# A change to a kernel

A Trainium2 kernel in Tile for eight cores. Each change is traced through the code before it is run; then its result is given, and at the end why.

## The inputs

From the reference program:

~~~python
D_MODEL = 1024
BATCH = 1
SEQ = 512
DEPTH = 1
MIX_WIDTH = D_MODEL
SSM_WIDTH = MIX_WIDTH // 2
ATTN_WIDTH = MIX_WIDTH - SSM_WIDTH
SSM_GROUP = 16
SSM_GROUPS = SSM_WIDTH // SSM_GROUP
SSM_STATE = 64
HEAD_DIM = 64
N_HEADS = ATTN_WIDTH // HEAD_DIM
IDX_HEADS = 8
IDX_DIM = 64
TOPK_MAX = 256
QBLOCK = 32
NUM_BUCKETS = 32
MAX_DISTANCE = 128
EPS = 1e-6
DT_MIN = 1e-3
DT_MAX = 1e-1
SPLITS = (SSM_WIDTH, SSM_WIDTH, ATTN_WIDTH, ATTN_WIDTH, ATTN_WIDTH, ATTN_WIDTH,
          IDX_HEADS * IDX_DIM, IDX_DIM, IDX_HEADS)
IN_WIDTH = 2 * SSM_WIDTH + 4 * ATTN_WIDTH + IDX_HEADS * IDX_DIM + IDX_DIM + IDX_HEADS
kernel_name = "hybrid_s5_dsa_parallel_heads"
~~~

The reference program's inputs, by name, type and shape, before any split over the cores:

~~~text
x: bfloat16 [1, 512, 1024]
c: bfloat16 [1, 1024]
rel_bias: bfloat16 [32, 8]
norm_g: bfloat16 [1, 1024]
w_ada: bfloat16 [1, 1024, 3072]
b_ada: bfloat16 [1, 3072]
w_in: bfloat16 [1, 1024, 3656]
q_gain: bfloat16 [1, 64]
k_gain: bfloat16 [1, 64]
a_re: bfloat16 [1, 32, 64]
a_im: bfloat16 [1, 32, 64]
log_dt: bfloat16 [1, 32]
b_re: bfloat16 [1, 32, 64, 16]
b_im: bfloat16 [1, 32, 64, 16]
c_re: bfloat16 [1, 32, 16, 64]
c_im: bfloat16 [1, 32, 16, 64]
d_skip: bfloat16 [1, 512]
w_glu: bfloat16 [1, 512, 512]
b_glu: bfloat16 [1, 512]
w_out: bfloat16 [1, 1024, 1024]
~~~

## The kernel

This version passes the check below. Parts that the changes do not touch are left out, as marked.

~~~python
import math
import ml_dtypes
import numpy as np
from concourse import bass, mybir
F32 = mybir.dt.float32
BF = mybir.dt.bfloat16
A = mybir.ActivationFunctionType
O = mybir.AluOpType
X = mybir.AxisListType.X
MESH = ("core_a", "core_b", "hbm")
GROUPS = [list(range(8))]
NEG = -1e30
MAGIC = 12582912.0
def input_shard_spec():
    return {
        "w_ada": (None, None, MESH),
        "b_ada": (None, MESH),
        "a_re": (None, MESH, None),
        "a_im": (None, MESH, None),
        "log_dt": (None, MESH),
        "b_re": (None, MESH, None, None),
        "b_im": (None, MESH, None, None),
# ... lines 23 to 48 left out
def kernel(tc, ins, outs):
# ... lines 50 to 59 left out
    pidv = v.partition_id()
    with (
# ... lines 62 to 67 left out
        tc.tile_pool(name="dr", bufs=1, space=bass.MemoryType.DRAM) as dr,
        tc.manual_schedule(),
    ):
        def T(shape, dt, name):
            return sb.tile(shape, dt, name=name)
        def P(shape, dt, name):
            return pp.tile(shape, dt, name=name, tag="p")
        wz = T([128, 512], BF, "wz")
        v.memset(wz[:], 0.0)
        zt = pz.tile([128, 512], F32, name="zt")
        warm = zt[0:64, 384:512]
        def keep_warm(n, cols=128):
            for _ in range(n):
                t.matmul(warm[:, 0:cols], wz[:, 0:64], wz[:, 0:cols], start=True, stop=True)
# ... lines 82 to 97 left out
        OH = T([33, 1024], BF, "OH")
        idf = T([128, 128], F32, "idf")
# ... lines 100 to 105 left out
        wA = T([128, 8, 136], BF, "wA")
        wB = T([128, 8, 128], BF, "wB")
        wR = T([128, 8, 256], BF, "wR")
        wr = w_in.rearrange("(k p) n -> p k n", p=128)
        def wcol(base):
            return wr[:, :, bass.ds(pid * 64 + base, 64)]
# ... lines 112 to 116 left out
        crl = T([32, 128], BF, "crl")
        cil = T([32, 128], BF, "cil")
        dsk = T([128, 2], BF, "dsk")
        rb = T([33, 8], BF, "rb")
# ... lines 121 to 129 left out
        def bcast(pairs, kind, waits):
            r = slots.pop(0)
            n = 0
            for o_, i_ in pairs:
                if kind == "ag":
                    n += cc.remote_dma_broadcast_einops(o_, i_, remote_sem=r, repeat="R p f -> S p R f")
                else:
                    n += cc.remote_dma_broadcast_einops(o_, i_, remote_sem=r, rearrange="R p S f -> S p R f")
            cc.wait_inc(r, n, acquire=waits)
        def sl(ap):
            return ap.rearrange("p (S f) -> p S f", S=8)
# ... lines 141 to 158 left out
        idb = cb[:, 0:128]
# ... lines 160 to 176 left out
        CL = T([128, 2, 2, 8, 32], BF, "CL")
# ... lines 178 to 210 left out
        NA = 9 + 128
        cyc = T([128, 2, 2, NA], F32, "cyc")
        cyr = T([128, 2, 2, NA], F32, "cyr")
        xT = T([128, 8, 512], BF, "xT")
        pts = [pl.tile([128, 4, 256], BF, name="pt", tag=f"L{kk}") for kk in range(4)]
        def xpose(i):
            for k in range(8):
                t.transpose(pts[i // 2 * 2 + k // 4][:, k % 4, 128 * (i % 2) : 128 * (i % 2) + 128], xs[:, i, 128 * k : 128 * k + 128], idb)
# ... lines 219 to 267 left out
        v.tensor_tensor(fr[:], fr[:], ft[:], O.subtract)
        v.tensor_scalar(fr4[:], fr[:], 4.0, None, O.mult)
        v.tensor_scalar(ft4[:], fr4[:], MAGIC, MAGIC, O.add, O.subtract)
        v.tensor_tensor(fr4[:], fr4[:], ft4[:], O.subtract)
        def xt_evac(kk, half):
            c = slice(256 * half, 256 * half + 256)
            (s.copy if kk else v.tensor_copy)(xT[:, 4 * kk : 4 * kk + 4, c], pts[2 * half + kk][:])
        xpose(0)
        xoT = T([128, 8, 2, 64], BF, "xoT")
        pxo = P([128, 4, 128], BF, "pxo")
        for i in range(4):
            t.transpose(pxo[:, i, :], xo[:, 128 * i : 128 * i + 128], idb)
        xpose(1)
        mv = T([128, 24], F32, "mv")
        s8 = T([128, 8], F32, "s8")
        shl = T([128, 8, 2], BF, "shl")
        msq = T([128, 8, 2], BF, "msq")
        v.tensor_copy(msq[:, :, 0], mall[:, :, 3])
        v.tensor_copy(mv[:].rearrange("p (r j) -> p r j", r=8), mall[:, :, 0:3])
        v.tensor_tensor(msq[:, :, 1], mall[:, :, 3], msq[:, :, 0], O.subtract)
        v.scalar_tensor_tensor(s8[:], mv[:, 8:16], 1.0, gb[:, 0:8], O.add, O.mult)
        v.tensor_copy(shl[:, :, 0], mv[:, 0:8])
        v.tensor_tensor(shl[:, :, 1], mv[:, 0:8], shl[:, :, 0], O.subtract)
        pms = P([128, 512], F32, "pms")
        for r in range(8):
            for hl in range(2):
                t.matmul(pms[:, 64 * r : 64 * r + 64], msq[:, r, hl : hl + 1].to_broadcast([128, 128]), id2b[:], start=hl == 0, stop=hl == 1)
        xt_evac(0, 0)
        v.tensor_tensor(lr[:], are[:], dtt[:], O.mult)
        for q in range(2):
            v.tensor_scalar(mag[:, q, :], jv, lr[:, q : q + 1], None, O.mult)
            v.tensor_scalar(cyc[:, q, 0, 0:9], jv, fr[:, q : q + 1], None, O.mult)
            v.tensor_scalar(cyc[:, q, 0, 9:NA], iom, fr4[:, q : q + 1], None, O.mult)
        v.tensor_scalar(cyc[:, :, 1, :], cyc[:, :, 0, :], 0.25, None, O.add)
        v.tensor_scalar(cyr[:], cyc[:], MAGIC, MAGIC, O.add, O.subtract)
        xpose(2)
        keep_warm(10)
        lnm = T([128, 512], F32, "lnm")
        s.activation(lnm[:], pms[:], A.Ln, scale=1.0 / 1024, bias=epsc[:])
        ivr = T([2, 512], F32, "ivr")
        s.activation(ivr[:], lnm[0:2, :], A.Exp, scale=0.5)
        xt_evac(1, 0)
        ivh = T([2, 512], BF, "ivh")
        s.copy(ivh[:], ivr[:])
        rsb = T([128, 512], F32, "rsb")
        s.activation(rsb[:], lnm[:], A.Exp, scale=-0.5)
        ivl = T([2, 512], BF, "ivl")
        iv2 = T([1, 512], F32, "iv2")
        s.activation(mag[:], mag[:], A.Exp)
        tri = T([128, 2, 2, NA], F32, "tri")
        s.preload_act_table_set("silu_and_others")
        ftab = dr.tile([8, 1024], BF, name="ftab")
        fsb = T([8, 1024], BF, "fsb")
        bst = T([128, 4, 512], BF, "bst")
        def window(row, nrows):
            base = ftab[row : row + 1, bass.ds(448 - pid * 64, 512)]
            return bass.AP(base.tensor, base.offset, [[1, 64], [2048, nrows], [1, 512]], runtime_checks=base.runtime_checks,
                           dep_tracking_offset=ftab[row : row + 1, 0:512].offset)
        wAh = T([128, 8, 136], BF, "wAh")
        wAl = T([128, 8, 136], BF, "wAl")
        wBh = T([128, 8, 128], BF, "wBh")
        wBl = T([128, 8, 128], BF, "wBl")
        wRs = T([128, 8, 256], BF, "wRs")
        def lo_part(w, hi, lo, k):
            v.scalar_tensor_tensor(lo[:, k, :], w[:, k, :], s8[:, k : k + 1], hi[:, k, :], O.mult, O.subtract)
        def brow_mm(w, n):
            pb = P([2, n], F32, "pb")
            for k in range(8):
                t.matmul(pb[:], shl[:, k, :], w[:, k, :], start=k == 0, stop=k == 7)
            return pb
        def brow_split(pb, n, name):
            bh = T([2, n], BF, name + "h")
            bl = T([2, n], BF, name + "l")
            v.tensor_copy(bh[:], pb[:])
            v.tensor_tensor(bl[:], pb[:], bh[:], O.subtract)
            return bh, bl
        def proj(ps, hi, lo, k):
            t.matmul(ps, hi[:, k, 0:128], xT[:, k, :], start=k == 0, stop=False)
            t.matmul(ps, lo[:, k, 0:128], xT[:, k, :], start=False, stop=False)
        def hi_pool(w, hi, k):
            g.tensor_scalar(hi[:, k, :], w[:, k, :], s8[:, k : k + 1], 1.0, O.mult, O.mult)
        pbA = brow_mm(wA, 136)
        for k in range(5):
            hi_pool(wA, wAh, k)
        psA2 = [pl.tile([128, 512], F32, name="psA", tag=f"L{half}") for half in range(2)]
        psA = [p_[:, 0:256] for p_ in psA2]
        def projA(k, half):
            for w in (wAh, wAl):
                t.matmul(psA[half], w[:, k, 0:128], xT[:, k, 256 * half : 256 * half + 256], start=k == 0 and w is wAh, stop=False)
        pbB = None
        for k in range(8):
            if k >= 5:
                v.tensor_scalar(wAh[:, k, :], wA[:, k, :], s8[:, k : k + 1], None, O.mult)
            lo_part(wA, wAh, wAl, k)
            projA(k, 0)
            if k == 4:
                xpose(3)
            if k == 6:
                xt_evac(0, 1)
        xt_evac(1, 1)
        for k in range(4):
            hi_pool(wB, wBh, k)
        g.tensor_tensor(ivl[:], ivr[:], ivh[:], O.subtract)
        for k in range(4, 8):
            hi_pool(wB, wBh, k)
        g.tensor_tensor(cyc[:], cyc[:], cyr[:], O.subtract)
        s.activation(tri[:], cyc[:], A.Sin, scale=6.283185)
        s.preload_act_table_set("natural_log_exp_and_others")
        for h in range(2):
            s.copy(xoT[:, 4 * h : 4 * h + 4, :, :],
                   pxo[:, :, 64 * h : 64 * h + 64].rearrange("p i (o q) -> p i o q", o=1).to_broadcast([128, 4, 2, 64]))
        bAh, bAl = brow_split(pbA, 136, "bA")
        pbB = brow_mm(wB, 128)
        for k in range(8):
            projA(k, 1)
        for half in range(2):
            c = slice(256 * half, 256 * half + 256)
            t.matmul(psA[half], bAh[:, 0:128], ivh[:, c], start=False, stop=False)
            t.matmul(psA[half], bAl[:, 0:128], ivh[:, c], start=False, stop=False)
            t.matmul(psA[half], bAh[:, 0:128], ivl[:, c], start=False, stop=True)
        qih = T([64, 512], BF, "qih")
        qil = T([64, 512], BF, "qil")
        kis = T([128, 512], BF, "kis")
        kih = T([128, 512], BF, "kih")
        lo_part(wB, wBh, wBl, 0)
        lo_part(wB, wBh, wBl, 1)
        lo_part(wB, wBh, wBl, 2)
        lo_part(wB, wBh, wBl, 3)
        for k in range(4, 8):
            lo_part(wB, wBh, wBl, k)
        for half in range(2):
            c = slice(256 * half, 256 * half + 256)
            s.copy(qih[:, c], psA[half][0:64, :])
            v.tensor_tensor(qil[:, c], psA[half][0:64, :], qih[:, c], O.subtract)
        bcast([(ist[0:64], sl(qih[:])), (ist[64:128], sl(qih[:])), (ilo[0:64], sl(qil[:])), (ilo[64:128], sl(qil[:]))], "a2a", [ist[:], ilo[:]])
        for half in range(2):
            c = slice(256 * half, 256 * half + 256)
            s.copy(kih[64:128, c], psA[half][64:128, :])
        for half in range(2):
            c = slice(256 * half, 256 * half + 256)
            v.tensor_tensor(kis[64:128, c], psA[half][64:128, :], kih[64:128, c], O.subtract)
            s.copy(kis[0:64, c], psA[half][64:128, :])
        v.tensor_copy(wg[64:128, 0, 0:2], kis[64:128, 0:2])
        ivo = T([2, 2, 2, 64], BF, "ivo")
        for d in range(2):
            v.tensor_copy(ivo[:, 0, d, :], ivh[:, bass.ds(pidv * 64, 64)])
            v.tensor_copy(ivo[:, 1, d, :], ivl[:, bass.ds(pidv * 64, 64)])
        rsP = T([128, 128], F32, "rsP")
        for k in range(4):
            s.activation(wRs[:, 2 * k + 1, :], wR[:, 2 * k + 1, :], A.Copy, scale=s8[:, 2 * k + 1 : 2 * k + 2])
        rsH = T([128, 256], F32, "rsH")
        lam = T([128, 2, 2, 9], F32, "lam")
        for i in range(2):
            g.tensor_tensor(lam[:, :, i, :], mag[:], tri[:, :, i, 0:9], O.mult)
        for h in range(2):
            g.tensor_copy(rsH[64 * h : 64 * h + 64, :], rsb[64 * h : 64 * h + 64, 256 * h : 256 * h + 256])
        for k in range(4):
            hi_pool(wR, wRs, 2 * k)
        psB = pl.tile([128, 512], F32, name="psB", tag="L3")
        pwq = P([128, 8], F32, "pwq")
        ivo_h = ivo[:, 0].rearrange("p o q -> p (o q)")
        ivo_l = ivo[:, 1].rearrange("p o q -> p (o q)")
        wq = T([128, 4], F32, "wq")
        dw = T([128, 4, 64], F32, "dw")
        for k in range(8):
            proj(psB[:], wBh, wBl, k)
            if k == 4:
                for kk in range(8):
                    for hl in (wAh, wAl):
                        t.matmul(pwq[:], xoT[:, kk].rearrange("p o q -> p (o q)"), hl[:, kk, 128:136], start=kk == 0 and hl is wAh, stop=False)
                t.matmul(pwq[:], ivo_h, bAh[:, 128:136], start=False, stop=False)
                t.matmul(pwq[:], ivo_h, bAl[:, 128:136], start=False, stop=False)
                t.matmul(pwq[:], ivo_l, bAh[:, 128:136], start=False, stop=True)
        bBh, bBl = brow_split(pbB, 128, "bB")
        v.tensor_copy(wq[0:64, :], pwq[0:64, 0::2])
        v.tensor_copy(wq[64:128, :], pwq[64:128, 1::2])
        for hp in range(4):
            v.tensor_scalar(dw[:, hp, :], id2[:], wq[:, hp : hp + 1], None, O.mult)
        t.matmul(psB[:], bBh[:], ivh[:], start=False, stop=False)
        t.matmul(psB[:], bBl[:], ivh[:], start=False, stop=False)
        t.matmul(psB[:], bBh[:], ivl[:], start=False, stop=True)
        sqB = T([128, 512], F32, "sqB")
        s.activation(sqB[:], psB[:], A.Square)
        s.activation(iv2[:], ivr[0:1, :], A.Square)
        lmn = T([128, 2, 9], F32, "lmn")
        nr = T([128, 2], F32, "nr")
        kre = T([128, 2], F32, "kre")
        kim = T([128, 2], F32, "kim")
        v.tensor_tensor(tm[:], are[:], are[:], O.mult)
        v.tensor_tensor(tm2[:], aim[:], aim[:], O.mult)
        v.tensor_tensor(den[:], tm[:], tm2[:], O.add)
        v.reciprocal(den[:], den[:])
        v.tensor_scalar(lmn[:], lam[:, :, 1, :], -1.0, None, O.mult)
        v.tensor_scalar(nr[:], lam[:, :, 1, 1], 1.0, None, O.subtract)
        v.tensor_tensor(tm[:], lam[:, :, 0, 1], aim[:], O.mult)
        v.tensor_tensor(kim[:], lam[:, :, 0, 1], are[:], O.mult)
        v.tensor_tensor(kre[:], nr[:], are[:], O.mult)
        v.tensor_tensor(tm2[:], nr[:], aim[:], O.mult)
        v.tensor_tensor(kre[:], kre[:], tm[:], O.add)
        v.tensor_tensor(kim[:], kim[:], tm2[:], O.subtract)
        v.tensor_tensor(kre[:], kre[:], den[:], O.mult)
        v.tensor_tensor(kim[:], kim[:], den[:], O.mult)
        def b3(ap, n):
            return ap.rearrange("p (q o) -> p q o", o=1).to_broadcast([128, 2, n])
# ... lines 472 to 478 left out
        g.tensor_tensor(t17[:], bre[:], b3(kim[:], 16), O.mult)
        g.tensor_tensor(Bre[:], Bre[:], t16[:], O.subtract)
        g.tensor_tensor(Bim[:], Bim[:], t17[:], O.add)
        def cb5(ap, n):
            return ap.rearrange("p (o c) -> p o c", o=1).to_broadcast([128, n, 16])
        def lb(src, lo_, n):
            return src[:, lo_ : lo_ + n].rearrange("p (j o) -> p j o", o=1).to_broadcast([128, n, 16])
        def powers(e, q, dst, j0, nj, blk0, x_re, x_im):
            for part in range(2):
                ta = sb.tile([128, 5, 16], F32, name="ta", tag=f"ta{e is g}", bufs=2)
                tb = sb.tile([128, 5, 16], F32, name="tb", tag=f"tb{e is g}", bufs=2)
# ... lines 490 to 492 left out
                e.tensor_tensor(tb[:, 0:nj, :], lb(lam[:, q, 0], j0, nj), cb5(a2, nj), O.mult)
                op = O.add if (part == 1 and dst is Gd) else O.subtract
                for h2 in range(2):
                    r_ = slice(64 * h2, 64 * h2 + 64)
# ... lines 497 to 501 left out
        for h in range(2):
            t.matmul(psS[64 * h : 64 * h + 64, :], J2[0:64, 0:64], cst[:, 256 * h : 256 * h + 256], start=True, stop=False)
        rls = []
        def diag(hp, last=False):
            for h in range(2):
                t.matmul(psS[64 * h : 64 * h + 64, :], dw[:, hp, :], rls[hp][:, 256 * h : 256 * h + 256], start=False, stop=last)
        for hp in range(4):
            pr = pl.tile([128, 512], F32, name="pr", tag=f"L{(2, 0, 1, 2)[hp]}")
            for lo in range(2):
                for h2 in range(2):
                    h = 2 * hp + h2
                    o_ = pr[64 * h2 : 64 * h2 + 64, :]
                    if lo == 0:
                        t.matmul(o_, ist[:, h, :], kis[:], start=True, stop=False)
                    else:
                        t.matmul(o_, ilo[:, h, :], kis[:], start=False, stop=True)
            rl = sb.tile([128, 512], F32, name="rl", tag="rl", bufs=4)
            rls.append(rl)
            if hp % 2 == 0:
                s.activation(rl[:], pr[:], A.Relu)
            else:
                v.tensor_scalar(rl[:], pr[:], 0.0, None, O.max)
            if hp >= 1:
                diag(hp - 1)
        diag(3, True)
        sco = T([128, 256], F32, "sco")
        scw = T([128, 256], F32, "scw")
        v.tensor_tensor(sco[:], psS, rsH[:], O.mult)
        hlB = T([128, 2, 512], BF, "hlB")
        inv = T([128, 512], F32, "inv")
        qn = T([128, 512], F32, "qn")
        gsc = T([128, 1], F32, "gsc")
        vloc = T([128, 4, 64], BF, "vloc")
        WT = T([128, 2, 2, 128], BF, "WT")
# ... lines 536 to 539 left out
        G_ = T([128, 2, 2, 128], F32, "G_")
# ... lines 541 to 544 left out
        ysn = T([128, 2, 2, 128], F32, "ysn")
        Tm = T([128, 2, 128], BF, "Tm")
        dskf = T([128, 2], F32, "dskf")
        gbc = T([128, 512], F32, "gbc")
        ps = {}
        pLs = []
        fills = {}
        gaps = []
        def trig(q, i):
            return tri[:, q, i, 9:NA].rearrange("p (o m) -> p o m", o=1).to_broadcast([128, 2, 128])
        def at(r):
            def deco(f):
                fills.setdefault(r, []).append(f)
                return f
            return deco
        pbR = brow_mm(wR, 256)
        bRh, bRl = brow_split(pbR, 256, "bR")
        pct = P([128, 2, 32], BF, "pct")
        t.transpose(pct[:, 0, :], crl[:], idb[0:32, 0:32])
        t.transpose(pct[:, 1, :], cil[:], idb[0:32, 0:32])
        Ct = T([128, 2, 2, 16], F32, "Ct")
        s.copy(Ct[:].rearrange("p r q c -> p r (q c)"), pct[:])
        ps["q"] = P([128, 512], F32, "pq")
        t.matmul(ps["q"][:], c64[:], iv2[:], start=True, stop=False)
        t.matmul(ps["q"][:], blk1[:], sqB[:], start=False, stop=True)
        s.activation(inv[:], ps["q"][:], A.Ln, scale=1.0 / 64)
        s.activation(inv[:], inv[:], A.Exp, scale=-0.5)
        s.preload_act_table_set("gelu_apprx_tanh_and_others")
        for j in range(4):
            s.copy(rsP[32 * j : 32 * j + 32, :], rsb[32 * j : 32 * j + 32, j::4])
        for n in range(2):
            pf = P([8, 512], F32, "pf")
            t.matmul(pf[:], rb[:], OH[:, 512 * n : 512 * n + 512], start=True, stop=True)
            s.copy(fsb[:, 512 * n : 512 * n + 512], pf[:])
        rsc = T([128, 4], F32, "rsc")
        prc = P([128, 4], F32, "prc")
        for i in range(4):
            t.matmul(prc[:, i : i + 1], rsb[0:1, 128 * i : 128 * i + 128], one1[:], start=True, stop=True)
        s.copy(rsc[:], prc[:])
        sp.dma_start(out=wg[:], in_=ins["w_glu"][0].rearrange("(q p) n -> p q n", p=128))
        wor = ins["w_out"][0].rearrange("(k p) n -> p k n", p=128)
        sp.dma_start(out=wo[:, 0:2, :], in_=wor[:, 0:2, :])
        sp.dma_start(out=ftab[0:8, :], in_=fsb[:])
        sp.dma_start(out=wo[:, 2:4, :], in_=wor[:, 2:4, :])
        for h2 in range(2):
            sp.dma_start(out=bst[64 * h2 : 64 * h2 + 64, :, :], in_=window(h2, 4))
        for i in range(2, 4):
            sp.dma_start(out=wo[:, 2 * i : 2 * i + 2, :], in_=wor[:, 2 * i : 2 * i + 2, :])
        U = T([128, 2, 128], BF, "U")
        psU = P([128, 2, 128], F32, "psU")
        for q in range(2):
            c0 = 192 + 32 * q
            for k in range(9):
                for j in range(4):
                    o_ = psU[32 * j : 32 * j + 32, q, :]
                    if k < 8:
                        t.matmul(o_, wRs[:, k, c0 : c0 + 32], xT[:, k, j::4], start=k == 0, stop=False, tile_position=(0, 32 * j))
                    else:
                        t.matmul(o_, bRh[:, c0 : c0 + 32], ivh[:, j::4], start=False, stop=True, tile_position=(0, 32 * j))
        v.tensor_scalar(gsc[0:64, :], gn[0:64, :], 0.125, None, O.mult)
        v.tensor_copy(gsc[64:128, :], gn[64:128, :])
        psV = P([128, 4, 64], F32, "psV")
        for i in range(4):
            for k in range(8):
                t.matmul(psV[:, i, :], xT[:, k, 128 * i : 128 * i + 128], wRs[:, k, 0:64], start=k == 0, stop=False)
            t.matmul(psV[:, i, :], ivh[:, 128 * i : 128 * i + 128], bRh[:, 0:64], start=False, stop=True)
        for i in range(4):
            s.activation(vloc[:, i, :], psV[:, i, :], A.Copy, scale=rsc[:, i : i + 1])
        pwt = P([128, 2, 2, 128], BF, "pwt")
        for q in range(2):
            for r in range(2):
                t.transpose(pwt[:, q, r, :], Gd[:, q, r].rearrange("p j c -> p (j c)"), idb)
        s.copy(WT[:], pwt[:])
        def piece(e):
            def deco(f):
                gaps.append((e, f))
                return f
            return deco
        def chunks(e, n, w, f, after=None):
            for i in range(n):
                @piece(e)
                def _(i=i):
                    f(slice(w * i, w * i + w))
                    if i == n - 1 and after:
                        after()
        for q in range(2):
            for part in range(2):
                ca = T([128, 5, 16], F32, f"ca{q}{part}")
                cb_ = T([128, 5, 16], F32, f"cb{q}{part}")
                @piece(0)
                def _(q=q, part=part, ca=ca, cb_=cb_):
                    a1, a2 = (Ct[:, 0, q, :], Ct[:, 1, q, :]) if part == 0 else (Ct[:, 1, q, :], Ct[:, 0, q, :])
                    v.tensor_tensor(ca[:], lb(lmn[:, q] if part else lam[:, q, 1], 0, 5), cb5(a1, 5), O.mult)
                    v.tensor_tensor(cb_[:], lb(lam[:, q, 0], 0, 5), cb5(a2, 5), O.mult)
                @piece(0)
                def _(q=q, part=part, ca=ca, cb_=cb_):
                    for h2 in range(2):
                        r_ = slice(64 * h2, 64 * h2 + 64)
                        v.tensor_tensor(CL[r_, q, part, 3:8, 16 * h2 : 16 * h2 + 16], ca[r_], cb_[r_], O.subtract)
        def after_u():
            ps["X"] = P([128, 2, 2, 128], F32, "pX")
            for q in range(2):
                for r in range(2):
                    t.matmul(ps["X"][:, q, r, :], WT[:, q, r, :], U[:, q, :], start=True, stop=True)
            s.copy(Xs[:], ps["X"][:])
            psC = P([128, 512], F32, "psC")
            ps["C"] = psC
            for k in range(8):
                t.matmul(psC[:], wRs[:, k, 64:192], xT[:, k, :], start=k == 0, stop=False)
            t.matmul(psC[:], bRh[:, 64:192], ivh[:], start=False, stop=True)
            ps["gt"] = P([128, 512], F32, "pgt")
            for k in range(8):
                h, i = k // 4, k % 4
                t.matmul(ps["gt"][64 * h : 64 * h + 64, 128 * i : 128 * i + 128], mv[:, 16 + k : 17 + k].to_broadcast([128, 64]), idf[:], start=True, stop=True)
            pT = P([128, 2, 128], F32, "pT")
            ps["T"] = pT
            for q in range(2):
                for r in range(2):
                    for j in range(4):
                        t.matmul(pT[32 * j : 32 * j + 32, q, :], Gd[:, q, r, 3, :],
                                 CL[:, q, r, 3 - j : 7 - j, :].rearrange("p j c -> p (j c)"),
                                 start=r == 0, stop=r == 1, tile_position=(0, 32 * j))
        @piece(8)
        def _():
            v.tensor_tensor(U[:], psU[:], rsP[:].rearrange("p (o m) -> p o m", o=1).to_broadcast([128, 2, 128]), O.mult)
            after_u()
        def after_qn():
            s.copy(hlB[:, 0, :], qn[:])
            g.tensor_tensor(hlB[:, 1, :], qn[:], hlB[:, 0, :], O.subtract)
            bcast([(qst[0:64], sl(hlB[0:64, 0, :])), (qst[64:128], sl(hlB[0:64, 0, :])), (qlo[:], sl(hlB[0:64, 1, :]))],
                  "a2a", [qst[:], qlo[:]])
            bcast([(kst[0:64], hlB[64:128, 0, :]), (kst[64:128], hlB[64:128, 1, :])], "ag", [kst[:]])
            bcast([(vall[:], vloc[:].rearrange("p i d -> p (i d)"))], "ag", [vall[:]])
            for q in range(2):
                g.tensor_tensor(xc[:, q], Xs[:, q], trig(q, 1), O.mult)
                g.tensor_tensor(xsn[:, q], Xs[:, q], trig(q, 0), O.mult)
                g.tensor_tensor(Xp[:, q, 0], xc[:, q, 0], xsn[:, q, 1], O.add)
                g.tensor_tensor(Xp[:, q, 1], xc[:, q, 1], xsn[:, q, 0], O.subtract)
        chunks(9, 4, 128, lambda c: v.scalar_tensor_tensor(qn[:, c], psB[:, c], gsc[:], inv[:, c], O.mult, O.mult), after_qn)
        def after_t1():
            s.activation(thC[:], t1C[:], A.Tanh, scale=0.5)
            s.copy(gbc[:], ps["gt"][:])
        chunks(15, 4, 128, lambda c: v.tensor_tensor(t1C[:, c], ps["C"][:, c], rsb[:, c], O.mult), after_t1)
        def scan(e, q, r):
            @piece(e)
            def _():
                v.tensor_tensor_scan(G_[:, q, r, :], mag[:, q, 4:5].to_broadcast([128, 128]), Xp[:, q, r, :], 0.0, O.mult, O.add)
                if r == 1:
                    g.tensor_tensor(yc[:, q], G_[:, q], trig(q, 1), O.mult)
                    g.tensor_tensor(ysn[:, q], G_[:, q], trig(q, 0), O.mult)
                    g.tensor_tensor(Sp[:, q, 0, 1:128], yc[:, q, 0, 0:127], ysn[:, q, 1, 0:127], O.subtract)
                    g.tensor_tensor(Sp[:, q, 1, 1:128], yc[:, q, 1, 0:127], ysn[:, q, 0, 0:127], O.add)
        for r in range(2):
            scan(20, 0, r)
        def after_si():
            bcast([(szb[0:64, 1:9], sl(siC[0:64, :])), (szb[64:128, 0:8], sl(siC[0:64, :])),
                   (sab[0:64, 1:9], sl(siC[64:128, :])), (sab[64:128, 0:8], sl(siC[64:128, :]))],
                  "a2a", [szb[:], sab[:]])
        chunks(21, 4, 128, lambda c: v.scalar_tensor_tensor(siC[:, c], thC[:, c], 1.0, t1C[:, c], O.add, O.mult), after_si)
        for q in range(2):
            @piece(23)
            def _(q=q):
                if q == 0:
                    v.tensor_copy(dskf[:], dsk[:])
                v.scalar_tensor_tensor(Tm[:, q, :], idf[:], dskf[:, q : q + 1], ps["T"][:, q, :], O.mult, O.add)
        for r in range(2):
            scan(26, 1, r)
        @at(10)
        def _():
            for hp in range(4):
                pL = pl.tile([128, 512], F32, name="pL", tag=f"L{hp}")
                pLs.append(pL)
                for lo in range(2):
                    for h2 in range(2):
                        h = 2 * hp + h2
                        o_ = pL[64 * h2 : 64 * h2 + 64, :]
                        if lo == 0:
                            t.matmul(o_, qst[:, h, :], kst[:, h, :], start=True, stop=False)
                        else:
                            t.matmul(o_, qlo[:, h, :], kst[0:64, h, :], start=False, stop=False)
                t.matmul(pL[:], J2, bst[:, hp, :], start=False, stop=False)
        yT = T([128, 8, 64], BF, "yT")
        zT = T([64, 512], BF, "zT")
# ... lines 728 to 733 left out
        def ssm_out():
            pY = P([64, 512], F32, "pY")
            pYv = pY[:].rearrange("c (m j) -> c j m", j=4)
            for j in range(4):
                for r in range(3):
                    for q in range(2):
                        o_ = pYv[32 * q : 32 * q + 32, j, :]
                        if r == 0:
                            t.matmul(o_, Tm[:, q, 32 * j : 32 * j + 32], U[:, q, :], start=True, stop=False, tile_position=(0, 32 * q))
                        else:
                            t.matmul(o_, CL[:, q, r - 1, 4 + j, :], Sp[:, q, r - 1, :], start=False, stop=r == 2, tile_position=(0, 32 * q))
            s.activation(zT[:], pY[:], A.Gelu_apprx_tanh)
            bcast([(zb[0:64, 1:9], sl(zT[:])), (zb[64:128, 0:8], sl(zT[:]))], "a2a", [zb[:]])
            g.tensor_scalar(bgh[:], bgl[:], 0.5, 1.0, O.mult, O.mult)
            s.preload_act_table_set("exp_and_others")
        srt = T([128, 128], F32, "srt")
        e2f = T([64, 2, 64], F32, "e2f")
        v.tensor_copy(e2f[:], idf[0:64, 0:64].rearrange("p (o q) -> p o q", o=1).to_broadcast([64, 2, 64]))
        cur = sco
        def gap(n, every=False):
            while gaps and gaps[0][0] <= n or gaps and every:
                gaps.pop(0)[1]()
                if not every:
                    break
        for r in range(16):
            m8 = srt[:, 8 * r : 8 * r + 8]
            v.max(out=m8, in_=cur[:])
            gap(2 * r)
            if r < 15:
# ... lines 763 to 765 left out
            for f in fills.get(r, ()):
                f()
            if r == 14:
                ssm_out()
            if 12 <= r < 15:
                t.matmul(warm[:, 0:8], onf[:, 0:64], m8, start=True, stop=True)
                keep_warm(8)
        gap(0, True)
        psh = P([64, 128], F32, "psh")
        t.matmul(psh[:], idf[64:128, 64:128], srt[64:128, :], start=True, stop=True)
        mrg = T([64, 129], F32, "mrg")
        v.tensor_tensor(mrg[:, 0:127], srt[0:64, 0:127], psh[:, 126::-1], O.min)
        v.tensor_copy(mrg[:, 127:128], srt[0:64, 127:128])
        v.tensor_copy(mrg[:, 128:129], psh[:, 127:128])
        thr = T([64, 1], F32, "thr")
        v.tensor_reduce(thr[:], mrg[:], X, O.max)
        pth = P([128, 1], F32, "pth")
        t.matmul(pth[:], e2f[:].rearrange("p o q -> p (o q)"), thr[:], start=True, stop=True)
        thr2 = T([128, 1], F32, "thr2")
        v.tensor_copy(thr2[:], pth[:])
        mneg = T([128, 256], BF, "mneg")
        v.tensor_scalar(mneg[:], sco[:], thr2[:], NEG, O.is_lt, O.mult)
        for hp in range(4):
            for h in range(2):
                t.matmul(pLs[hp][:, 256 * h : 256 * h + 256], E2[h], mneg[:], start=False, stop=h == 1)
        nm = T([128, 4], F32, "nm")
        sm = T([128, 4], F32, "sm")
        rd = T([128, 4], F32, "rd")
        pe = T([128, 4, 512], BF, "pe")
        PT = T([128, 4, 4, 128], BF, "PT")
        pya = zt[:, 0:256].rearrange("p (a b) -> p a b", a=4)
        def att_max(hp):
            v.tensor_reduce(nm[:, hp : hp + 1], pLs[hp][:], X, O.max, negate=True)
            s.activation(pe[:, hp, :], pLs[hp][:], A.Exp, bias=nm[:, hp : hp + 1], accum_out=sm[:, hp : hp + 1])
        def att_t(hp):
            v.reciprocal(rd[:, hp : hp + 1], sm[:, hp : hp + 1])
            v.tensor_scalar(pe[:, hp, :], pe[:, hp, :], rd[:, hp : hp + 1], None, O.mult)
            pPT = P([128, 4, 128], BF, "pPT")
            for kt in range(4):
                t.transpose(pPT[:, kt, :], pe[:, hp, 128 * kt : 128 * kt + 128], idb)
            if hp % 2 == 0:
                s.copy(PT[:, hp], pPT[:])
            else:
                v.tensor_copy(PT[:, hp], pPT[:])
        def att_v(hp):
            for kt in range(4):
                for h2 in range(2):
                    h = 2 * hp + h2
                    t.matmul(pya[64 * h2 : 64 * h2 + 64, hp, :], vall[:, h, 64 * kt : 64 * kt + 64],
                             PT[:, hp, kt, 64 * h2 : 64 * h2 + 64], start=kt == 0, stop=kt == 3)
        att_max(0)
        att_max(1)
# ... lines 818 to 831 left out
        for c in range(4):
            s.activation(thG[:, c, :], pG[:, c, :], A.Tanh, scale=0.5, bias=bgh[:, c : c + 1])
        v.scalar_tensor_tensor(zg[:], thG[:], 1.0, zv, O.add, O.mult)
        v.scalar_tensor_tensor(yT[:, 0:4, :], zg[:], 0.25, szv, O.mult, O.mult)
        v.scalar_tensor_tensor(yT[:, 4:8, :], pya[:], 0.5, sav, O.mult, O.mult)
# ... lines 837 to 839 left out
        for n in range(2):
            po = pl.tile([128, 256], F32, name="po", tag=f"L{n}")
# ... lines 842 to 852 left out
~~~

## The check

Each version is built for the chip and then run in the instruction-level simulator with its race detector on. The run must end, and the outputs must be finite and agree with the reference within bounds. A version can fail by a data race, a semaphore race, a deadlock, NaN or inf, wrong values, a read of memory that it has not written, or a refusal by the build. The simulator fills memory that was never written with NaN and refuses most reads of bytes that still belong to an earlier tile. Tile gives a tile its slot at its first write; tiles of one tag take their slots in the order in which the code first writes them, while other ready work may be reordered; a deadlock over slots is found when the kernel is built.

## Change 1, to the kernel above

~~~diff
--- before.py
+++ after.py
@@ -298,8 +298,6 @@
             v.tensor_scalar(mag[:, q, :], jv, lr[:, q : q + 1], None, O.mult)
             v.tensor_scalar(cyc[:, q, 0, 0:9], jv, fr[:, q : q + 1], None, O.mult)
             v.tensor_scalar(cyc[:, q, 0, 9:NA], iom, fr4[:, q : q + 1], None, O.mult)
-        v.tensor_scalar(cyc[:, :, 1, :], cyc[:, :, 0, :], 0.25, None, O.add)
-        v.tensor_scalar(cyr[:], cyc[:], MAGIC, MAGIC, O.add, O.subtract)
         xpose(2)
         keep_warm(10)
         lnm = T([128, 512], F32, "lnm")
@@ -315,7 +313,6 @@
         iv2 = T([1, 512], F32, "iv2")
         s.activation(mag[:], mag[:], A.Exp)
         tri = T([128, 2, 2, NA], F32, "tri")
-        s.preload_act_table_set("silu_and_others")
         ftab = dr.tile([8, 1024], BF, name="ftab")
         fsb = T([8, 1024], BF, "fsb")
         bst = T([128, 4, 512], BF, "bst")
@@ -347,7 +344,7 @@
         def hi_pool(w, hi, k):
             g.tensor_scalar(hi[:, k, :], w[:, k, :], s8[:, k : k + 1], 1.0, O.mult, O.mult)
         pbA = brow_mm(wA, 136)
-        for k in range(5):
+        for k in range(8):
             hi_pool(wA, wAh, k)
         psA2 = [pl.tile([128, 512], F32, name="psA", tag=f"L{half}") for half in range(2)]
         psA = [p_[:, 0:256] for p_ in psA2]
@@ -356,23 +353,23 @@
                 t.matmul(psA[half], w[:, k, 0:128], xT[:, k, 256 * half : 256 * half + 256], start=k == 0 and w is wAh, stop=False)
         pbB = None
         for k in range(8):
-            if k >= 5:
-                v.tensor_scalar(wAh[:, k, :], wA[:, k, :], s8[:, k : k + 1], None, O.mult)
             lo_part(wA, wAh, wAl, k)
             projA(k, 0)
-            if k == 4:
+            if k == 0:
                 xpose(3)
-            if k == 6:
+            if k == 3:
                 xt_evac(0, 1)
         xt_evac(1, 1)
+        s.preload_act_table_set("silu_and_others")
+        v.tensor_scalar(cyc[:, :, 1, :], cyc[:, :, 0, :], 0.25, None, O.add)
+        v.tensor_scalar(cyr[:], cyc[:], MAGIC, MAGIC, O.add, O.subtract)
+        v.tensor_tensor(cyc[:], cyc[:], cyr[:], O.subtract)
         for k in range(4):
             hi_pool(wB, wBh, k)
         g.tensor_tensor(ivl[:], ivr[:], ivh[:], O.subtract)
         for k in range(4, 8):
             hi_pool(wB, wBh, k)
-        g.tensor_tensor(cyc[:], cyc[:], cyr[:], O.subtract)
         s.activation(tri[:], cyc[:], A.Sin, scale=6.283185)
-        s.preload_act_table_set("natural_log_exp_and_others")
         for h in range(2):
             s.copy(xoT[:, 4 * h : 4 * h + 4, :, :],
                    pxo[:, :, 64 * h : 64 * h + 64].rearrange("p i (o q) -> p i o q", o=1).to_broadcast([128, 4, 2, 64]))
@@ -393,8 +390,10 @@
         lo_part(wB, wBh, wBl, 1)
         lo_part(wB, wBh, wBl, 2)
         lo_part(wB, wBh, wBl, 3)
-        for k in range(4, 8):
-            lo_part(wB, wBh, wBl, k)
+        ivo = T([2, 2, 2, 64], BF, "ivo")
+        for d in range(2):
+            v.tensor_copy(ivo[:, 0, d, :], ivh[:, bass.ds(pidv * 64, 64)])
+            v.tensor_copy(ivo[:, 1, d, :], ivl[:, bass.ds(pidv * 64, 64)])
         for half in range(2):
             c = slice(256 * half, 256 * half + 256)
             s.copy(qih[:, c], psA[half][0:64, :])
@@ -403,26 +402,23 @@
         for half in range(2):
             c = slice(256 * half, 256 * half + 256)
             s.copy(kih[64:128, c], psA[half][64:128, :])
+            v.tensor_tensor(kis[64:128, c], psA[half][64:128, :], kih[64:128, c], O.subtract)
         for half in range(2):
             c = slice(256 * half, 256 * half + 256)
-            v.tensor_tensor(kis[64:128, c], psA[half][64:128, :], kih[64:128, c], O.subtract)
             s.copy(kis[0:64, c], psA[half][64:128, :])
+        for k in range(4, 8):
+            lo_part(wB, wBh, wBl, k)
         v.tensor_copy(wg[64:128, 0, 0:2], kis[64:128, 0:2])
-        ivo = T([2, 2, 2, 64], BF, "ivo")
-        for d in range(2):
-            v.tensor_copy(ivo[:, 0, d, :], ivh[:, bass.ds(pidv * 64, 64)])
-            v.tensor_copy(ivo[:, 1, d, :], ivl[:, bass.ds(pidv * 64, 64)])
+        s.preload_act_table_set("natural_log_exp_and_others")
         rsP = T([128, 128], F32, "rsP")
-        for k in range(4):
-            s.activation(wRs[:, 2 * k + 1, :], wR[:, 2 * k + 1, :], A.Copy, scale=s8[:, 2 * k + 1 : 2 * k + 2])
         rsH = T([128, 256], F32, "rsH")
         lam = T([128, 2, 2, 9], F32, "lam")
         for i in range(2):
             g.tensor_tensor(lam[:, :, i, :], mag[:], tri[:, :, i, 0:9], O.mult)
         for h in range(2):
             g.tensor_copy(rsH[64 * h : 64 * h + 64, :], rsb[64 * h : 64 * h + 64, 256 * h : 256 * h + 256])
-        for k in range(4):
-            hi_pool(wR, wRs, 2 * k)
+        for k in range(8):
+            hi_pool(wR, wRs, k)
         psB = pl.tile([128, 512], F32, name="psB", tag="L3")
         pwq = P([128, 8], F32, "pwq")
         ivo_h = ivo[:, 0].rearrange("p o q -> p (o q)")
@@ -430,25 +426,18 @@
         wq = T([128, 4], F32, "wq")
         dw = T([128, 4, 64], F32, "dw")
         for k in range(8):
+            for hl in (wAh, wAl):
+                t.matmul(pwq[:], xoT[:, k].rearrange("p o q -> p (o q)"), hl[:, k, 128:136], start=k == 0 and hl is wAh, stop=False)
+        t.matmul(pwq[:], ivo_h, bAh[:, 128:136], start=False, stop=False)
+        t.matmul(pwq[:], ivo_h, bAl[:, 128:136], start=False, stop=False)
+        t.matmul(pwq[:], ivo_l, bAh[:, 128:136], start=False, stop=True)
+        for k in range(4):
             proj(psB[:], wBh, wBl, k)
-            if k == 4:
-                for kk in range(8):
-                    for hl in (wAh, wAl):
-                        t.matmul(pwq[:], xoT[:, kk].rearrange("p o q -> p (o q)"), hl[:, kk, 128:136], start=kk == 0 and hl is wAh, stop=False)
-                t.matmul(pwq[:], ivo_h, bAh[:, 128:136], start=False, stop=False)
-                t.matmul(pwq[:], ivo_h, bAl[:, 128:136], start=False, stop=False)
-                t.matmul(pwq[:], ivo_l, bAh[:, 128:136], start=False, stop=True)
         bBh, bBl = brow_split(pbB, 128, "bB")
         v.tensor_copy(wq[0:64, :], pwq[0:64, 0::2])
         v.tensor_copy(wq[64:128, :], pwq[64:128, 1::2])
         for hp in range(4):
             v.tensor_scalar(dw[:, hp, :], id2[:], wq[:, hp : hp + 1], None, O.mult)
-        t.matmul(psB[:], bBh[:], ivh[:], start=False, stop=False)
-        t.matmul(psB[:], bBl[:], ivh[:], start=False, stop=False)
-        t.matmul(psB[:], bBh[:], ivl[:], start=False, stop=True)
-        sqB = T([128, 512], F32, "sqB")
-        s.activation(sqB[:], psB[:], A.Square)
-        s.activation(iv2[:], ivr[0:1, :], A.Square)
         lmn = T([128, 2, 9], F32, "lmn")
         nr = T([128, 2], F32, "nr")
         kre = T([128, 2], F32, "kre")
@@ -523,7 +512,22 @@
                 v.tensor_scalar(rl[:], pr[:], 0.0, None, O.max)
             if hp >= 1:
                 diag(hp - 1)
+            if hp < 3:
+                proj(psB[:], wBh, wBl, 4 + hp)
         diag(3, True)
+        proj(psB[:], wBh, wBl, 7)
+        t.matmul(psB[:], bBh[:], ivh[:], start=False, stop=False)
+        t.matmul(psB[:], bBl[:], ivh[:], start=False, stop=False)
+        t.matmul(psB[:], bBh[:], ivl[:], start=False, stop=True)
+        sqB = T([128, 512], F32, "sqB")
+        s.activation(sqB[:], psB[:], A.Square)
+        s.activation(iv2[:], ivr[0:1, :], A.Square)
+        pct = P([128, 2, 32], BF, "pct")
+        t.transpose(pct[:, 0, :], crl[:], idb[0:32, 0:32])
+        t.transpose(pct[:, 1, :], cil[:], idb[0:32, 0:32])
+        Ct = T([128, 2, 2, 16], F32, "Ct")
+        pbR = brow_mm(wR, 256)
+        bRh = T([2, 256], BF, "bRh")
         sco = T([128, 256], F32, "sco")
         scw = T([128, 256], F32, "scw")
         v.tensor_tensor(sco[:], psS, rsH[:], O.mult)
@@ -557,30 +561,25 @@
                 fills.setdefault(r, []).append(f)
                 return f
             return deco
-        pbR = brow_mm(wR, 256)
-        bRh, bRl = brow_split(pbR, 256, "bR")
-        pct = P([128, 2, 32], BF, "pct")
-        t.transpose(pct[:, 0, :], crl[:], idb[0:32, 0:32])
-        t.transpose(pct[:, 1, :], cil[:], idb[0:32, 0:32])
-        Ct = T([128, 2, 2, 16], F32, "Ct")
-        s.copy(Ct[:].rearrange("p r q c -> p r (q c)"), pct[:])
         ps["q"] = P([128, 512], F32, "pq")
         t.matmul(ps["q"][:], c64[:], iv2[:], start=True, stop=False)
         t.matmul(ps["q"][:], blk1[:], sqB[:], start=False, stop=True)
+        s.copy(bRh[:], pbR[:])
+        s.copy(Ct[:].rearrange("p r q c -> p r (q c)"), pct[:])
+        for j in range(4):
+            s.copy(rsP[32 * j : 32 * j + 32, :], rsb[32 * j : 32 * j + 32, j::4])
         s.activation(inv[:], ps["q"][:], A.Ln, scale=1.0 / 64)
         s.activation(inv[:], inv[:], A.Exp, scale=-0.5)
         s.preload_act_table_set("gelu_apprx_tanh_and_others")
-        for j in range(4):
-            s.copy(rsP[32 * j : 32 * j + 32, :], rsb[32 * j : 32 * j + 32, j::4])
-        for n in range(2):
-            pf = P([8, 512], F32, "pf")
-            t.matmul(pf[:], rb[:], OH[:, 512 * n : 512 * n + 512], start=True, stop=True)
-            s.copy(fsb[:, 512 * n : 512 * n + 512], pf[:])
         rsc = T([128, 4], F32, "rsc")
         prc = P([128, 4], F32, "prc")
         for i in range(4):
             t.matmul(prc[:, i : i + 1], rsb[0:1, 128 * i : 128 * i + 128], one1[:], start=True, stop=True)
         s.copy(rsc[:], prc[:])
+        for n in range(2):
+            pf = P([8, 512], F32, "pf")
+            t.matmul(pf[:], rb[:], OH[:, 512 * n : 512 * n + 512], start=True, stop=True)
+            s.copy(fsb[:, 512 * n : 512 * n + 512], pf[:])
         sp.dma_start(out=wg[:], in_=ins["w_glu"][0].rearrange("(q p) n -> p q n", p=128))
         wor = ins["w_out"][0].rearrange("(k p) n -> p k n", p=128)
         sp.dma_start(out=wo[:, 0:2, :], in_=wor[:, 0:2, :])
@@ -631,12 +630,12 @@
             for part in range(2):
                 ca = T([128, 5, 16], F32, f"ca{q}{part}")
                 cb_ = T([128, 5, 16], F32, f"cb{q}{part}")
-                @piece(0)
+                @piece(4)
                 def _(q=q, part=part, ca=ca, cb_=cb_):
                     a1, a2 = (Ct[:, 0, q, :], Ct[:, 1, q, :]) if part == 0 else (Ct[:, 1, q, :], Ct[:, 0, q, :])
                     v.tensor_tensor(ca[:], lb(lmn[:, q] if part else lam[:, q, 1], 0, 5), cb5(a1, 5), O.mult)
                     v.tensor_tensor(cb_[:], lb(lam[:, q, 0], 0, 5), cb5(a2, 5), O.mult)
-                @piece(0)
+                @piece(4)
                 def _(q=q, part=part, ca=ca, cb_=cb_):
                     for h2 in range(2):
                         r_ = slice(64 * h2, 64 * h2 + 64)
@@ -681,6 +680,12 @@
                 g.tensor_tensor(Xp[:, q, 0], xc[:, q, 0], xsn[:, q, 1], O.add)
                 g.tensor_tensor(Xp[:, q, 1], xc[:, q, 1], xsn[:, q, 0], O.subtract)
         chunks(9, 4, 128, lambda c: v.scalar_tensor_tensor(qn[:, c], psB[:, c], gsc[:], inv[:, c], O.mult, O.mult), after_qn)
+        for q in range(2):
+            @piece(13)
+            def _(q=q):
+                if q == 0:
+                    v.tensor_copy(dskf[:], dsk[:])
+                v.scalar_tensor_tensor(Tm[:, q, :], idf[:], dskf[:, q : q + 1], ps["T"][:, q, :], O.mult, O.add)
         def after_t1():
             s.activation(thC[:], t1C[:], A.Tanh, scale=0.5)
             s.copy(gbc[:], ps["gt"][:])
@@ -701,12 +706,6 @@
                    (sab[0:64, 1:9], sl(siC[64:128, :])), (sab[64:128, 0:8], sl(siC[64:128, :]))],
                   "a2a", [szb[:], sab[:]])
         chunks(21, 4, 128, lambda c: v.scalar_tensor_tensor(siC[:, c], thC[:, c], 1.0, t1C[:, c], O.add, O.mult), after_si)
-        for q in range(2):
-            @piece(23)
-            def _(q=q):
-                if q == 0:
-                    v.tensor_copy(dskf[:], dsk[:])
-                v.scalar_tensor_tensor(Tm[:, q, :], idf[:], dskf[:, q : q + 1], ps["T"][:, q, :], O.mult, O.add)
         for r in range(2):
             scan(26, 1, r)
         @at(10)
@@ -752,8 +751,9 @@
         cur = sco
         def gap(n, every=False):
             while gaps and gaps[0][0] <= n or gaps and every:
-                gaps.pop(0)[1]()
-                if not every:
+                e = gaps.pop(0)
+                e[1]()
+                if not every and not (gaps and gaps[0][0] == e[0] == 4 and len(gaps) % 2):
                     break
         for r in range(16):
             m8 = srt[:, 8 * r : 8 * r + 8]
@@ -769,10 +769,11 @@
                 ssm_out()
             if 12 <= r < 15:
                 t.matmul(warm[:, 0:8], onf[:, 0:64], m8, start=True, stop=True)
-                keep_warm(8)
+                keep_warm(10)
         gap(0, True)
         psh = P([64, 128], F32, "psh")
         t.matmul(psh[:], idf[64:128, 64:128], srt[64:128, :], start=True, stop=True)
+        keep_warm(6)
         mrg = T([64, 129], F32, "mrg")
         v.tensor_tensor(mrg[:, 0:127], srt[0:64, 0:127], psh[:, 126::-1], O.min)
         v.tensor_copy(mrg[:, 127:128], srt[0:64, 127:128])
@@ -781,6 +782,7 @@
         v.tensor_reduce(thr[:], mrg[:], X, O.max)
         pth = P([128, 1], F32, "pth")
         t.matmul(pth[:], e2f[:].rearrange("p o q -> p (o q)"), thr[:], start=True, stop=True)
+        keep_warm(6)
         thr2 = T([128, 1], F32, "thr2")
         v.tensor_copy(thr2[:], pth[:])
         mneg = T([128, 256], BF, "mneg")
@@ -803,6 +805,7 @@
             pPT = P([128, 4, 128], BF, "pPT")
             for kt in range(4):
                 t.transpose(pPT[:, kt, :], pe[:, hp, 128 * kt : 128 * kt + 128], idb)
+            keep_warm(4)
             if hp % 2 == 0:
                 s.copy(PT[:, hp], pPT[:])
             else:
~~~

### Trace

1. Hunks in order. (a) `cyc` part 1 and `cyr` leave the early VectorE block. (b) The silu preload moves. (c) `hi_pool(wA, wAh, k)` covers 8 blocks; VectorE's k>=5 branch goes. (d) `xpose(3)` moves to k=0 and `xt_evac(0, 1)` to k=3; `cyc -= cyr` moves from `g` to `v`; the natural_log preload goes later. (e) `ivo` moves up, and `lo_part(wB..)` 4-7 moves below the `kis` writes. (f) `wRs` is written entirely by `g`. (g) `pwq` precedes `proj`; `proj` 4-7, the row terms, `sqB` and `iv2` move into or after the hp loop. (h) `pct` and `pbR` move up, in swapped order; `bRh` becomes an `s.copy` and `bRl` vanishes. (i) `rsP`, `prc`, `pf` are reordered. (j) CL pieces go to 4, Tm to 13; `gap` may pop two. (k) More `keep_warm`, also in `att_t`.

2. Is `cyc` complete before Sin? `cyc[:, q, 0, ...]` is written early for both q. After `xt_evac(1, 1)`, part 1 is written from part 0, then `cyr` from all of `cyc`, then the subtraction, all on `v` with tracked dependencies. `s.activation(tri[:], cyc[:], A.Sin...)` is traced after them, and `g` reads `tri` into `lam` later. The operands are SBUF F32. It closes on the subtract line.

3. Does a function run without its set? ScalarE now does Ln, Exp (`ivr`, `rsb`, `mag`), then silu, Sin, copies into `xoT`, `qih`, `kih`, `kis`, then natural_log. The Trainium skill says that copy sits in every set as filler. Square, Relu and Ln/Exp for `inv` follow the natural_log load, and the gelu preload comes after `inv`. No transcendental is stranded.

4. The A loop by hand. k=0: `lo_part` reads `wAh[0]` (from `g`), `projA(0,0)` writes L0 once pts[0] is evacuated, then `xpose(3)` fills pts[2] and pts[3]. k=3: `xt_evac(0, 1)` on `v` waits for `xpose(3)`, which PE reaches after `projA(0,0)`, needing only `lo_part` 0, already ahead on `v`. k=4: `projA` reads xT blocks 4-7 of half 0, written by `xt_evac(1, 0)` on ScalarE earlier. k=7: `wAh[7]` comes from `g`, which waits on none of this. `projA(k, 1)` comes after both evacuations of half 1. No cycle here.

5. `ivo` reads `ivl`, which `g` writes between the wB blocks: `g.tensor_tensor(ivl[:], ivr[:], ivh[:], O.subtract)`. That precedes the new reads in the trace and needs only `ivr` and `ivh`. `pwq` then reads `xoT`, `wAh`, `wAl`, `ivo`, `bAh`, `bAl`, all written above it. Are `wBl` 4-7 ready for `proj`? They are traced after `kis` and before `proj(psB[:], wBh, wBl, 4 + hp)`. Closed by that order.

6. Does splitting the psB group spoil it? `proj` 0 carries start; 1-7 and the row terms have start=False; the last has stop. psB has tag L3, while pr takes L2, L0, L1, L2. A start in pr clears only its own bank. hp=0 runs `proj` 4, hp=1 5, hp=2 6, and 7 follows `diag(3, True)`. Nothing starts in L3 in between, and psS is not in a tile of tag L3 in the printed lines (its definition is left out). The eight blocks appear once each.

7. Slots of tag "p". The buffer count is left out; suppose three. First writes run pxo, pms, pbA, pbB, pwq, pct, pbR, pq, prc, pf, pf, psU, psV, pwt, pX, psC, pgt, pT, pY, psh, pth. pbB needs pms freed: the Ln read into `lnm`. pwq and pct need pbA (`bAl`) and pxo freed: `s.copy(xoT...)`, behind Sin, which waits for `v` work needing only `lo_part` and evacuations. pbR needs pbB (`bBl`), before `wq` on `v`; pq needs pwq (`wq` copies). prc needs pbR: the `bRh` copy. The first pf needs pct: the Ct copy. The second needs pq: the Ln read.

8. ScalarE there: `sqB`, `iv2`, bRh, Ct, rsP, Ln, Exp, rsc, fsb. PE: pct, pbR, pq, prc, pf. Every wait points backwards in both queues. psU needs prc (`rsc`), psV and pwt the two pf copies. If psS were itself a "p" tile, pq would wait for pwq or psS, both read by `v` before needing anything later. No deadlock appears.

9. Is `bRl` still read? The printed consumers, psU, psV and psC, use `bRh` only. `s.copy(bRh[:], pbR[:])` reads PSUM F32 and writes bf16 SBUF, which is legal. wRs block 1, formerly ScalarE's, is now written by `hi_pool(wR, wRs, k)` with all operands in SBUF, so the GpSimd PSUM ban is not touched.

10. `gap` by hand. Pieces: 8 CL, 1 U, 4 qn, 2 Tm, 4 t1C, 2 scan, 4 siC, 2 scan = 27. At n=4 the first pop leaves 26, even: break. n=5 pops one, leaves 25 with head 4, pops another, leaves 24: break. n=6 and n=7 pop two each; n=8 pops the eighth, head is 8: break. So each CL write follows its `ca`, `cb_`. Lines 763-765 are partly left out; with one more gap per round, U is at 9, qn 10-13, Tm 14-15, t1C 16-19, scans 20-21, siC 22-25, scans 26-27.

11. Is anything read before its piece? `pT` in `after_u` at n=9 reads CL 3:8, finished at n=8. Tm at 14 reads `ps["T"]`, traced at 9. The fill at r=10 follows gap(20), after qn and its broadcast at 13, and pL tag L3 needs psB freed by qn. `ssm_out` at r=14 follows Tm, U and the last scan at 27. Were there only even gaps, scans would be traced too late; the old order at 28-29 would equally need the odd gaps. That rests on hidden lines the diff leaves alone.

12. Do pY, psh, pth still get slots? pY needs pT (Tm, 14-15), psh needs psC (t1C at 16-19), pth needs pgt (`gbc` copy in `after_t1`). All are earlier in the trace.

13. `keep_warm` in `att_t` starts groups in the zt bank, clearing bits on partitions 0-63. Can a pya group be open? `att_v` runs kt=0..3 whole inside one call, and `att_t` cannot fall inside it. The skill says first_mm clears bits, not data, so finished pya columns 0:256 survive; warm covers 384:512. VectorE's read of pya is in the same tile, hence ordered against PE. The two `keep_warm(6)` precede pya's first start.

14. The DMA of `ftab` still follows both fsb copies by dependency; `rsP` is read by U at 9, long after. Broadcast order in the code is unchanged, so `slots.pop(0)` hands out the same semaphores.

15. Weighing. The riskiest new access is the split psB group with `proj` 4-7 threaded through the hp loop, closed by the pr tags `(2, 0, 1, 2)[hp]`, which never touch L3. Next is the pct/pbR slot order, closed by the bRh and Ct copies ahead of Ln. No fault was found; the remaining doubt is in left-out lines. The forecast is that it passes.

Verdict before the run: it passes the check (chance of passing: 85 in 100).

### Result

The version passed the check.

## Why change 1 passed

A near version read memory that it had not written, or went out of bounds:

~~~text
concourse.bass_interp.WorkerFailure: Worker process crashed during simulation: 7 (exit code 1)
Worker 7 raised RuntimeError: Attempt to read data for sbuf tensor Sp_191 (id: 51) accessed memory that's partially uninitialized
~~~

From that version to this one:

~~~diff
--- before.py
+++ after.py
@@ -631,10 +631,10 @@
                 ca = T([128, 5, 16], F32, f"ca{q}{part}")
                 cb_ = T([128, 5, 16], F32, f"cb{q}{part}")
-                @piece(5)
+                @piece(4)
                 def _(q=q, part=part, ca=ca, cb_=cb_):
                     a1, a2 = (Ct[:, 0, q, :], Ct[:, 1, q, :]) if part == 0 else (Ct[:, 1, q, :], Ct[:, 0, q, :])
                     v.tensor_tensor(ca[:], lb(lmn[:, q] if part else lam[:, q, 1], 0, 5), cb5(a1, 5), O.mult)
                     v.tensor_tensor(cb_[:], lb(lam[:, q, 0], 0, 5), cb5(a2, 5), O.mult)
-                @piece(5)
+                @piece(4)
                 def _(q=q, part=part, ca=ca, cb_=cb_):
                     for h2 in range(2):
@@ -681,4 +681,10 @@
                 g.tensor_tensor(Xp[:, q, 1], xc[:, q, 1], xsn[:, q, 0], O.subtract)
         chunks(9, 4, 128, lambda c: v.scalar_tensor_tensor(qn[:, c], psB[:, c], gsc[:], inv[:, c], O.mult, O.mult), after_qn)
+        for q in range(2):
+            @piece(13)
+            def _(q=q):
+                if q == 0:
+                    v.tensor_copy(dskf[:], dsk[:])
+                v.scalar_tensor_tensor(Tm[:, q, :], idf[:], dskf[:, q : q + 1], ps["T"][:, q, :], O.mult, O.add)
         def after_t1():
             s.activation(thC[:], t1C[:], A.Tanh, scale=0.5)
@@ -701,10 +707,4 @@
                   "a2a", [szb[:], sab[:]])
         chunks(21, 4, 128, lambda c: v.scalar_tensor_tensor(siC[:, c], thC[:, c], 1.0, t1C[:, c], O.add, O.mult), after_si)
-        for q in range(2):
-            @piece(23)
-            def _(q=q):
-                if q == 0:
-                    v.tensor_copy(dskf[:], dsk[:])
-                v.scalar_tensor_tensor(Tm[:, q, :], idf[:], dskf[:, q : q + 1], ps["T"][:, q, :], O.mult, O.add)
         for r in range(2):
             scan(26, 1, r)
@@ -752,6 +752,7 @@
         def gap(n, every=False):
             while gaps and gaps[0][0] <= n or gaps and every:
-                gaps.pop(0)[1]()
-                if not every:
+                e = gaps.pop(0)
+                e[1]()
+                if not every and not (gaps and gaps[0][0] == e[0] == 4 and len(gaps) % 2):
                     break
         for r in range(16):
~~~

The easiest break is the piece queue: `ssm_out()` at r == 14 reads `Sp[:, q, r - 1, :]`, so both `scan(26, 1, r)` pieces must already have been popped. The printed call is `gap(2 * r)`. A second, odd call per round lies in left-out lines and is inferred, so about 30 calls, n = 0 to 29, precede that read.

The passing version queues 27 pieces. The first CL piece goes at n=4, then `len(gaps) % 2` lets two go at n=5, 6 and 7 and one at n=8. U follows at 9, qn at 10-13, Tm at 14-15, t1C at 16-19, the q=0 scans at 20-21, siC at 22-25 and the q=1 scans at 26-27. Two calls remain.

The near version popped one piece per call from n=5: CL 5-12, U 13, qn 14-17, t1C 18-21, scans 22-23, siC 24-27, Tm 28-29, and the q=1 scans only at n=30 and in the closing `gap(0, True)`. That fits the message that `Sp_191` is partially uninitialized. The reader is likely the `Sp` matmul for q=1; the message names no instruction.

`@piece(4)` alone would put the last scan at n=30 (not run), so the paired pop is also needed. The earlier kernel was protected by `@piece(0)`, which put the scans at 28-29.

On a chip. No chip run of this version is shown, and a pass in the simulator leaves that open.

The trace in hindsight. The forecast was right. Steps 10 and 11 decided it: their recount of 27 pieces, with the last scans at 26-27, agrees with the code and covers the very read that failed in the near version. Step 15 ranked the split psB group as riskiest and left out this queue margin.

One detail of step 11 is false: `pT` reads `CL[:, q, r, 3 - j : 7 - j, :]`, blocks 0-6 over the four j, not 3:8; the pieces write blocks 3-7, so the writer of blocks 0-2 lies in left-out lines. Steps 10 and 11 rested on an inferred odd gap in left-out lines, step 7 on a supposed three buffers, and step 3 on unprinted contents of the silu set. The pass settles the build's doubt about slot deadlock and the simulator's about unwritten reads; it does not confirm the supposed buffer count.

To carry over. When queued pieces are moved to later rounds or popped at another rate, recount the pops up to the fixed round that reads their results, and check that the last writer is emitted before it.
